# A change to a kernel

A Trainium2 kernel in raw Bass. Each change is traced through the code before it is run; then its result is given, and at the end why.

## The inputs

From the reference program:

~~~python
D_MODEL = 1024
BATCH = 1
SEQ = 512
DEPTH = 1
GRID_W = 64
D_MIX = D_MODEL
EPS = 1e-6
CONV_W = 256
CONV_K = 3
NA_HEADS = 4
NA_DH = 64
NA_W = NA_HEADS * NA_DH
NA_KH = 8
NA_KW = 16
GDN_HEADS = 4
GDN_DK = 128
GDN_DV = 128
GDN_W = GDN_HEADS * GDN_DV
GDN_CONV_K = 3
GDN_CHUNK = 64
GDN_QKV = 2 * GDN_HEADS * GDN_DK + GDN_W
IN_SPLITS = (CONV_W, CONV_W, CONV_W, NA_W, NA_W, NA_W, GDN_QKV, GDN_W, 2 * GDN_HEADS, 2 * GDN_HEADS)
D_IN = 3 * CONV_W + 3 * NA_W + GDN_QKV + GDN_W + 4 * GDN_HEADS
N_GROUPS = 4
EXPERTS_PER_GROUP = 8
N_EXPERTS = N_GROUPS * EXPERTS_PER_GROUP
TOP_K = 2
D_EXPERT = 512
MOE_BLOCK = 256
CHUNK = 64
GM_BLOCK = 128
GM_GROUP_DIM = 128
GM_WIDTH = D_MODEL
GM_GROUPS = GM_WIDTH // GM_GROUP_DIM
HG_DK = 128
HG_DV = 128
HG_HEADS = D_MODEL // 128
HG_KWIDTH = HG_HEADS * HG_DK
HG_WIDTH = HG_HEADS * HG_DV
HG_CHUNK = 16
D_FF = -((-8 * D_MODEL) // (3 * 256)) * 256
PLE_DIM = 256
ALPHA = (2.0 * DEPTH) ** 0.25
BETA = (8.0 * DEPTH) ** -0.25
def setup_inputs(seed=0):
    out = dict(first_inputs(seed))
    for name, value in second_inputs(seed + 1).items():
        if name != "x":
            out[name + "_2"] = value
    for name, value in third_inputs(seed + 2).items():
        if name != "x":
            out[name + "_3"] = value
    return out
def setup_inputs(seed=0):
    import zlib
    import numpy as np
    out = dict(_drawn_inputs(seed))
    spreads = {}
    factors = {'gdn_norm_w': 2.909,
     'router_group_b': 4.058,
     'router_expert_b': 3.47,
     'post_norm1_3': 8.0,
     'conv_b_3': 2.783,
     'conv_ln_g_3': 2.692,
     'conv_b_out_3': 2.743,
     'lambda_q1_3': 8.0,
     'lambda_k1_3': 6.316,
     'head_norm_3': 3.004,
     'pre_norm2_3': 2.756}
    for name, (base, spread) in spreads.items():
        noise = np.random.default_rng([zlib.crc32(name.encode()), seed]).standard_normal(out[name].shape)
        drawn = base * np.exp(spread * noise) if base else spread * noise
        out[name] = __import__('jax').numpy.asarray(drawn.astype(out[name].dtype))
    for name, factor in factors.items():
        out[name] = (out[name] * factor).astype(out[name].dtype)
    return out
~~~

## The kernel

This version passes the check below. Parts that the changes do not touch are left out, as marked.

~~~python
from contextlib import ExitStack
import concourse.bass as bass
from concourse import mybir
ALU = mybir.AluOpType
ACT = mybir.ActivationFunctionType
AX_X = mybir.AxisListType.X
F32 = mybir.dt.float32
R = mybir.dt.float32r
I32 = mybir.dt.int32
U32 = mybir.dt.uint32
P = 128
T = 512
TT = T // P
D = 1024
KD = D // P
# ... lines 16 to 18 left out
NA_H, NA_DH, GRID, NA_ROWS = 4, 64, 64, 8
RPB_H, RPB_W = 15, 31
# ... lines 21 to 57 left out
NORMS = ("n1", "n2", "n3", "ln0", "ln1", "ln2", "pre1", "conv_ln", "post1", "pre2", "post2")
SHIFTED = ("n1", "n2", "ln0", "ln1", "ln2", "pre1", "conv_ln", "pre2")
CENTERED = ("ln0", "ln1", "ln2", "conv_ln")
# ... lines 61 to 97 left out
def plan(w):
    layers, order = {}, []
    def layer(name, mat, pieces, tiles):
        view = mat.rearrange("(k p) n -> p k n", p=P)
        gs = []
# ... lines 103 to 179 left out
        g.index, g.slot, g.load, g.held = i, slot, loads[slot], held[slot]
        g.also = None
        held[slot], slot = g, (slot + 1) % places
        g.first_tile = tile
# ... lines 184 to 191 left out
def build(nc, w, out):
    L, order = plan(w)
    ctx = ExitStack()
    with ctx:
        sems = {}
        def sem(name):
            if name not in sems:
                sems[name] = ctx.enter_context(nc.semaphore(name))
            return sems[name]
        def signal(name):
            return sem(CHAIN_OF[name][0])
        def seen(name, value):
            chain, base = CHAIN_OF[name]
            return sem(chain), base + value
# ... lines 206 to 241 left out
        def col(name, j=0, n=1):
            return vecs[:, COL[name] + j:COL[name] + j + n]
# ... lines 244 to 266 left out
                pe.wait_ge(sem("tile_read"), tile - 3)
        def ring_tile(g):
            return ring[:, g.slot, 0:g.kt * g.cols].rearrange("p (k n) -> p k n", k=g.kt)
        def project(pe, gs, rhs, first=None):
            for g in gs:
                weights_here(pe, g)
                for m in range(g.tiles):
                    tile = g.first_tile + m
                    bank_free(pe, tile)
                    for k in range(g.kt):
                        if first and g is gs[0] and m == 0:
                            first(k)
# ... lines 279 to 288 left out
        def project_deep(pe, gs, rhs):
            at, k_at = 0, 0
            for g in gs:
# ... lines 292 to 305 left out
        class Slice:
            def __init__(self, g, m=None, k0=None):
                self.g, self.m, self.k0 = g, m, k0
                self.first = not m and not k0
                self.free = self.before = None
            def raw(self):
                t = ring_tile(self.g)
                return t[:, :, self.m * P:(self.m + 1) * P] if self.k0 is None else t[:, self.k0:self.k0 + 2, :]
# ... lines 314 to 321 stand in the diff
            return slices
        def tile_slices(*gs):
            slices = []
            for g in gs:
                for m in range(g.tiles):
                    slices.append(Slice(g, m=m))
                    slices[-1].free = ("tile_ready", g.first_tile + m + 1)
            return number(slices)
        def deep_slices(*gs):
            slices = []
            for g in gs:
                for k0 in range(0, g.kt, 2):
                    s = Slice(g, k0=k0)
                    if k0 + 2 < g.kt:
                        used_count[0] += 1
                        s.free = ("slice_used", used_count[0])
                    else:
                        s.free = g.release
                    slices.append(s)
            return number(slices)
        def split_high(act, s, high, rhs=None, rhs_high=None):
            if s.before:
                act.wait_ge(sem(s.before.free[0]), s.before.free[1])
            if s.first:
                act.wait_ge(sem(f"ring_loaded{s.g.slot}"), 16 * s.g.load)
            if rhs is not None:
                act.activation(parts(rhs_high(s.q % 2)), rhs, ACT.Copy)
            act.activation(parts(s.shaped(high(s.q % 2))), s.raw(), ACT.Copy).then_inc(sem("split_high"), 1)
        def split_low(eng, s, high, rhs=None, rhs_high=None, rhs_low=None):
            eng.wait_ge(sem("split_high"), s.q + 1)
# ... lines 352 to 358 stand in the diff
            return pe.matmul(out, parts(w_low), parts(r_high), start=False, stop=stop)
# ... lines 360 to 366 stand in the diff
                        pe.wait_ge(*ready(k))
                    out = bank[tile % 4][:]
                    pe.matmul(out, parts(w_high[:, k, :]), parts(r_high(k)), start=(k == 0), stop=False)
                    pe.matmul(out, parts(s.raw()[:, k, :]), parts(r_high(k)), start=False, stop=False)
            for i, s in enumerate(slices):
                tile, w_high = s.g.first_tile + s.m, s.shaped(high(s.q % 2))
                for k in range(s.g.kt):
                    if i == 0:
                        first(k)
# ... lines 376 to 385 stand in the diff
                    if i == 0 and first:
                        first(k)
                    mm = three_passes(pe, bank[tile % 4][:], w_high[:, k, :], s.raw()[:, k, :], r_high(k), r_low(k),
                                      k == 0, k == g.kt - 1)
                    if k == 1 and between:
# ... lines 391 to 402 stand in the diff
                    c = slice(t * P, (t + 1) * P)
                    for k in range(2):
                        if g is slices[0].g and t == 0:
                            first(s.k0 + k)
                        mm = three_passes(pe, bank[(g.first_tile + t) % 4][:], l_high(s.k0 + k)[:, c],
                                          l_low(s.k0 + k)[:, c], s.shaped(high(s.q % 2))[:, k, :], s.raw()[:, k, :],
# ... lines 409 to 412 left out
                    mm.then_inc(sem(s.free[0]), 1)
        def project_deep_split(pe, slices, high, r_high, r_low, start=True):
# ... lines 415 to 421 stand in the diff
                    c = slice(m * P, (m + 1) * P)
                    for k in range(2):
                        t = slice(k * T, (k + 1) * T)
                        mm = three_passes(pe, bank[(g.first_tile + m) % 4][:], s.shaped(high(s.q % 2))[:, k, c],
                                          s.raw()[:, k, c], r_high(s.q % 2)[:, t], r_low(s.q % 2)[:, t],
# ... lines 427 to 432 left out
        def high_of(act, dst, src):
            return act.activation(parts(dst), src, ACT.Copy)
        def low_of(dve, t, high):
            return dve.tensor_tensor(parts(t), t, parts(high), ALU.subtract)
        def read_tile(eng, tile, first=False):
            eng.wait_ge(sem("tile_ready"), tile + 1)
            if first and tile:
                eng.wait_ge(sem("tile_read"), tile)
            return bank[tile % 4]
        def tiles_of(*gs):
            return [g.first_tile + m for g in gs for m in range(g.tiles)]
        def norm_at(n, what, v):
            shifted = [m for m in NORMS if m in SHIFTED]
            centered = [m for m in NORMS if m in CENTERED]
            rows_ = [m for m in NORMS if m != "n3"]
            among, per = {"squared": (NORMS, KD), "summed": (NORMS, KD), "std": (NORMS, 1), "rstd": (NORMS, 1),
                          "scaled": (rows_, KD), "out": (shifted, KD), "mean": (centered, 1),
                          "centered": (centered, KD)}[what]
            return sem(f"norm_{what}"), among.index(n) * per + v
# ... lines 452 to 454 left out
        def norm_mean(pe, k, src):
            mm = pe.matmul(bank[5][:], sq("mean"), src(k), start=(k == 0), stop=(k == KD - 1))
            if k == KD - 1:
                mm.then_inc(sem("norm_mean"), 1)
        def norm_sum(pe, n, k, squares):
            pe.wait_ge(*norm_at(n, "squared", k + 1))
            pe.matmul(bank[4][:], sq("mean"), squares(k % 2), start=(k == 0),
                      stop=(k == KD - 1)).then_inc(sem("norm_summed"), 1)
        def norm_mean_pe(pe, src, ready=()):
            for s, v in ready:
                pe.wait_ge(s, v)
            for k in range(KD):
                norm_mean(pe, k, src)
        def norm_pe(pe, n, src, squares, ready=(), mean=True):
            if n in CENTERED and mean:
                norm_mean_pe(pe, src, ready)
            for k in range(KD):
                norm_sum(pe, n, k, squares)
        def norm_square(eng, n, k, src, squares):
            if k >= 2:
                eng.wait_ge(*norm_at(n, "summed", k - 1))
# ... lines 476 to 480 left out
        def norm_root(act, n, rstd, e, src=None):
            act.wait_ge(*norm_at(n, "summed", KD))
            act.activation(rstd, bank[4][:] if src is None else src, ACT.Ln, bias=e).then_inc(sem("norm_std"), 1)
            act.wait_ge(*norm_at(n, "std", 1))
            act.activation(rstd, rstd, ACT.Exp, scale=-0.5).then_inc(sem("norm_rstd"), 1)
        def norm_act(act, n, src, squares, rstd, e, shift=None, dst=None, ready=(), func=ACT.Identity,
                     high=None, between=None, each=None, squared=False, var=None, also=None, begin=None):
            for s, v in ready:
                act.wait_ge(s, v)
            act.preload_act_table_set("natural_log_exp_and_others")
            for k in range(KD) if not squared else ():
                if n in CENTERED:
                    act.wait_ge(*norm_at(n, "centered", k + 1))
# ... lines 494 to 496 left out
            if between:
                between()
# ... lines 499 to 503 left out
            if n in SHIFTED:
                for k in range(KD):
                    act.wait_ge(*norm_at(n, "scaled", k + 1))
                    out = parts(high(k)) if high else dst(k)
                    act.activation(out, dst(k), func, bias=shift(k)).then_inc(sem("norm_out"), 1)
# ... lines 509 to 512 left out
        def norm_dve(dve, n, src, rstd, gain, dst, xc=None, ready=(), between=None,
# ... lines 514 to 516 left out
            if n in CENTERED:
                dve.wait_ge(*norm_at(n, "mean", 1))
# ... lines 519 to 526 left out
            dve.wait_ge(*norm_at(n, "rstd", 1))
# ... lines 528 to 537 left out
        Hn = lambda k: h[:, k, :]
        W = lambda i: A[:, i, :]
# ... lines 540 to 544 left out
        def setup_act(act):
# ... lines 546 to 549 left out
            act.activation(small[:, 4:12], col("c", 0, 8), ACT.Silu).then_inc(signal("cond"), 1)
            act.activation(small[:, 86:94], col("c_3", 0, 8), ACT.Silu).then_inc(signal("cond3"), 1)
        def bias_loads(sp):
            for half in range(2):
                dst = bias[64 * half:64 * half + 64, :, 64 * half:64 * half + RPB_H * GRID]
                sp.dma_start(dst, w["na_bias"]).then_inc(sem("bias_in"), 16)
# ... lines 556 to 579 left out
            dve.wait_ge(sem("tile_read"), g.first_tile + 1)
# ... lines 581 to 597 left out
            dve.tensor_copy(mod_raw[:, j:j + 4], b[:, 0:4]).then_inc(sem("tile_read"), 1)
            dve.wait_ge(sem("tile_read"), g.first_tile + 1)
# ... lines 600 to 619 left out
        def ada_act(act, g, first=False):
            b = read_tile(act, g.first_tile, first)
            j = 4 * (g.c0 // 512)
            act.activation(mod_raw[:, j:j + 4], b[:, 0:4], ACT.Copy).then_inc(sem("tile_read"), 1)
# ... lines 624 to 628 left out
                dve.wait_ge(sem("tile_read"), g.first_tile + 1)
# ... lines 630 to 648 left out
        gdn_slices = tile_slices(*(L[f"gdn_in{i}"][0] for i in range(3)))
        kv_slices = number([Slice(kv, m=m) for m in range(2)])
        value_slices = number([ValueSlice(kv, m=2, k0=k0) for k0 in (0, 4)])
        xq_slices, cc_slices, z_slices = tile_slices(*L["xq_in"]), tile_slices(*L["cc_in"]), tile_slices(*L["z_in"])
# ... lines 653 to 666 left out
        def in_project(pe, slices):
            for s in slices:
                project_split(pe, [s], in_high(s), in_x_high, Hn)
        def in_pe(pe):
            project_begin(pe, gdn_slices[:2], lambda slot: A[:, 2 * slot:2 * slot + 2, :].rearrange("p a n -> p (a n)"),
                          in_x_high, Hn, lambda k: norm_at("n1", "out", k + 1),
# ... lines 673 to 687 left out
            pe.wait_ge(sem("tile_read"), g.first_tile + 1)
# ... lines 689 to 692 left out
            in_project(pe, kv_slices[1:])
            for t in range(TT):
                tile, c = kv.first_tile + 2 + t, slice(t * P, (t + 1) * P)
# ... lines 696 to 702 stand in the diff
                mm.then_inc(sem("tile_ready"), 1)
            sum_pe(pe, L["ada7"][0])
            gdn_gates_pe(pe)
# ... lines 706 to 719 left out
        def in_act(act):
            def silu(j):
                act.wait_ge(*seen("gdn_conved", j + 1))
                act.activation(W(12 + j), W(44 + j % 2), ACT.Silu).then_inc(signal("gdn_silu"), 1)
# ... lines 724 to 734 left out
                act.activation(W(12 + j), b[:], ACT.Copy).then_inc(sem("tile_read"), 1)
# ... lines 736 to 741 left out
            act.activation(ab_rows, b[0:16, :], ACT.Copy).then_inc(sem("tile_read"), 1)
            b = read_tile(act, kv.first_tile)
            act.activation(W(8), b[:], ACT.Copy).then_inc(sem("tile_read"), 1)
# ... lines 745 to 749 left out
            act.activation(W(9), b[:], ACT.Copy).then_inc(sem("tile_read"), 1)
# ... lines 751 to 753 left out
                act.activation(nv[:, t, :], b[:, 0:256], ACT.Copy).then_inc(sem("tile_read"), 1)
# ... lines 755 to 757 left out
            for i, (dst, tile) in enumerate(zip((4, 5, 6, 7, 0, 1, 2, 3), tiles_of(*L["xq_in"], *L["cc_in"]))):
# ... lines 759 to 763 left out
                act.activation(W(dst), b[:], ACT.Copy).then_inc(sem("tile_read"), 1)
            ada_act(act, L["ada9"][0])
            for j, tile in enumerate(tiles_of(*L["z_in"])):
# ... lines 767 to 769 left out
                act.activation(W(24 + j), b[:], ACT.Silu).then_inc(sem("tile_read"), 1)
        def conv3(dve, step, dst, src, taps):
            step(dve.tensor_scalar(dst, src, taps(1), None, ALU.mult))
            step(dve.scalar_tensor_tensor(dst[:, 1:T], src[:, 0:T - 1], taps(0), dst[:, 1:T], ALU.mult, ALU.add))
            return dve.scalar_tensor_tensor(dst[:, 0:T - 1], src[:, 1:T], taps(2), dst[:, 0:T - 1], ALU.mult, ALU.add)
# ... lines 775 to 777 left out
        def in_low(dve, k):
            dve.wait_ge(*norm_at("n1", "out", k + 1))
            dve.scalar_tensor_tensor(parts(Hn(k)), Hn(k), mod[:, k:k + 1], parts(in_x_high(k)), ALU.add,
                                     ALU.subtract).then_inc(sem("in_low"), 1)
        def in_dve(dve):
# ... lines 783 to 788 left out
            for j, tile in enumerate(gdn_tiles):
# ... lines 790 to 795 left out
                dve.wait_ge(sem("tile_read"), tile + 1)
                if j >= 2:
                    dve.wait_ge(*seen("gdn_silu", j - 1))
                conv3(dve, step, W(44 + j % 2), W(12 + j),
                      lambda i, j=j: col("gdn_conv_w", 12 * i + j)).then_inc(signal("gdn_conved"), 1)
# ... lines 801 to 814 left out
                dve.wait_ge(sem("tile_read"), L["cc_in"][0].first_tile + 4)
# ... lines 816 to 857 left out
            pe.wait_ge(sem("tile_read"), L["xq_in"][0].first_tile + 4)
            scores(0)
            pe.wait_ge(sem("tile_read"), L["z_in"][0].first_tile + 4)
# ... lines 861 to 1147 left out
        def inverse_dve(dve, b, d, k, step):
# ... lines 1149 to 1162 left out
            else:
                dst = {8: s(S_NEAR_T), 9: s(S_2T), 10: own(W(36 + 4 * d + b))}[k]
# ... lines 1165 to 1350 left out
        def out_pe(pe):
            project_split(pe, out_slices, out_high, mixed_high, lambda k: W(MIXED[k]),
                          first=lambda k: pe.wait_ge(sem("mixed_split"), k + 1),
                          behind=lambda k: norm_sum(pe, "n2", k, TMP))
# ... lines 1355 to 1359 left out
                act.wait_ge(sem("tile_read"), L["out"][0].first_tile + j + 1)
# ... lines 1361 to 1367 left out
                    .then_inc(sem("tile_read"), 1)
# ... lines 1369 to 1419 left out
        def tokens_pe(pe):
            pe.wait_ge(sem("route_in"), 32)
            for k in range(KD):
                pe.wait_ge(*norm_at("n2", "out", k + 1))
# ... lines 1424 to 1733 left out
                dve.tensor_scalar(gain_mean(k), sq("mean"), col("final_norm_w", k), None, ALU.mult)
# ... lines 1735 to 1773 left out
        def moe_act(act):
# ... lines 1775 to 1781 left out
            def silu(i):
                act.wait_ge(sem("moe_gated"), i + 1)
                act.wait_ge(sem("moe_hid"), i + 1)
                act.activation(gate_act, bank[4][:], ACT.Silu).then_inc(sem("moe_silu"), 1)
# ... lines 1786 to 1799 left out
        def combine_pe(pe):
# ... lines 1801 to 1803 left out
            mm.then_inc(sem("norm_mean"), 1)
# ... lines 1805 to 1809 left out
        def sum_apart(pe, n, squares, out):
            for k in range(KD):
                pe.wait_ge(*norm_at(n, "squared", k + 1))
# ... lines 1813 to 1818 left out
        def n3_ln0_act(act):
            act.preload_act_table_set("natural_log_exp_and_others")
            for k in range(KD):
                act.wait_ge(*norm_at("ln0", "centered", k + 1))
# ... lines 1823 to 1828 left out
        TMP = lambda i: W(44 + i)
# ... lines 1830 to 1879 left out
        def block1_act(act):
            setup_act(act)
            norm_act(act, "n1", X, n1_sq, n1_r, eps, shift=lambda k: mod[:, k:k + 1], dst=Hn,
                     high=in_x_high, begin=lambda: in_begin_act(act), ready=((sem("x_in"), 16), seen("small_set", 1)))
# ... lines 1884 to 1946 left out
        def block1_pool(pool):
# ... lines 1948 to 1967 left out
        def block2_loads(act):
            act.wait_ge(*norm_at("n3", "squared", 1))
# ... lines 1970 to 2004 left out
        def gmlp_pe(pe):
# ... lines 2006 to 2021 left out
            project_split(pe, wa_slices, gm_high, y_high, lambda k: W(8 + k),
                          first=lambda k: pe.wait_ge(sem("y_a_split"), k + 1))
# ... lines 2024 to 2033 left out
                    dve.tensor_tensor(v_tok(t)[:, c], b[:], row2(3)[:, c], ALU.add).then_inc(sem("tile_read"), 1)
# ... lines 2035 to 2060 left out
            dve.wait_ge(sem("tile_read"), L["u2"][-1].first_tile + 4)
# ... lines 2062 to 2075 left out
                dve.wait_ge(sem("tile_read"), tile + 1)
# ... lines 2077 to 2084 left out
        def gmlp_act(act):
# ... lines 2086 to 2089 left out
                    act.wait_ge(sem("tile_read"), g.first_tile + t + 1)
                    v = v_tok(t)[:, 512 * j:512 * j + 512]
                    act.activation(v, v, ACT.Gelu_apprx_tanh).then_inc(signal("v_gelu"), 1)
            for j, tile in enumerate(tiles_of(*L["u2"])):
                split_high(act, gm_slices[10 + j], gm_high)
                b = read_tile(act, tile, j == 0)
                act.activation(W(8 + j), b[:], ACT.Gelu_apprx_tanh, bias=col("b_in_2", j)).then_inc(sem("tile_read"), 1)
# ... lines 2097 to 2105 left out
                act.activation(W(j), b[:], ACT.Copy).then_inc(sem("tile_read"), 1)
# ... lines 2107 to 2113 left out
                    .then_inc(sem("tile_read"), 1)
# ... lines 2115 to 2136 left out
        def lb_dve(dve):
            dve.tensor_tensor(small[:, 152:160], col("hg_lb_logits_2", 0, 8), col("hg_lb_logits_2", 8, 8),
                              ALU.subtract).then_inc(signal("lb_diff"), 1)
            dve.tensor_scalar(neg_bf, col("b_in_2", 24, 8), -1.0, None, ALU.mult).then_inc(signal("lb_diff"), 1)
# ... lines 2141 to 2145 left out
        def hg_in_act(act):
# ... lines 2147 to 2149 left out
            for j, tile in enumerate(tiles_of(*L["f2"])):
# ... lines 2151 to 2153 left out
                act.activation(W(16 + j), b[:], ACT.Sigmoid, bias=col("b_in_2", 24 + j)).then_inc(sem("tile_read"), 1)
# ... lines 2155 to 2157 left out
            for j, tile in enumerate(tiles_of(*L["q2"])):
                split_high(act, fqi_slices[10 + j], fqi_high)
                b = read_tile(act, tile)
                act.activation(W(24 + j), b[:], ACT.Silu, bias=col("b_in_2", 16 + j)).then_inc(sem("tile_read"), 1)
# ... lines 2162 to 2167 left out
                dve.wait_ge(sem("tile_read"), tile + 1)
# ... lines 2169 to 2180 left out
                    dve.tensor_tensor(i_tok(t)[:, c], b[:], bias_i[:, c], ALU.add).then_inc(sem("tile_read"), 1)
# ... lines 2182 to 2187 left out
            dve.wait_ge(sem("tile_read"), L["i2"][-1].first_tile + 4)
# ... lines 2189 to 2200 left out
            pe.wait_ge(sem("tile_read"), L["wo2"][0].first_tile + k + 1)
            norm_mean(pe, k, X)
        def hg_pe(pe):
            project_split(pe, fq_slices, fqi_high, X, Hn, first=lambda k: pe.wait_ge(*seen("x0_moved", k + 1)))
# ... lines 2205 to 2237 left out
            def head_of(j):
                def between(i):
# ... lines 2240 to 2245 left out
            def sums_of(m):
                def between(i):
# ... lines 2248 to 2259 left out
            project_split(pe, wb_slices, wbo_high, lambda k: W(8 + k), lambda k: W(24 + k),
                          first=lambda k: pe.wait_ge(sem("y_b_split"), k + 1))
            project_split(pe, wo_slices, wbo_high, lambda k: W(16 + k), W,
                          first=lambda k: pe.wait_ge(sem("merged_split"), k + 1), behind=lambda k: wo_mean(pe, k))
# ... lines 2264 to 2345 left out
                dve.tensor_tensor(W(16 + j), W(16 + j), b[:], ALU.mult).then_inc(sem("tile_read"), 1)
                dve.wait_ge(sem("tile_read"), tile + 1)
# ... lines 2348 to 2355 left out
                dve.scalar_tensor_tensor(X(j), X(j), ALPHA, b[:], ALU.mult, ALU.add).then_inc(sem("tile_read"), 1)
        def hg_act(act):
# ... lines 2358 to 2375 left out
            for j, tile in enumerate(tiles_of(*L["g2"])):
# ... lines 2377 to 2387 left out
                act.activation(h[:, j, :], b[:], ACT.Identity, bias=col("b_in_2", 40 + j)).then_inc(sem("tile_read"), 1)
# ... lines 2389 to 2404 left out
            act.wait_ge(sem("tile_read"), L["g2"][-1].first_tile + 4)
            for j in range(HH):
                act.activation(h[:, j, :], h[:, j, :], ACT.Silu).then_inc(sem("hg_gates"), 1)
            for j, tile in enumerate(tiles_of(*L["gb2"])):
                b = read_tile(act, tile)
                act.activation(W(16 + j), b[:], ACT.Sigmoid, bias=col("b_in_2", 56 + j)).then_inc(sem("tile_read"), 1)
# ... lines 2411 to 2470 left out
        def ffn2_act(act):
            for j, tile in enumerate(tiles_of(*L["pg2"])):
                split_high(act, ffn_slices[j + 2], ffn_high)
                b = read_tile(act, tile, j == 0)
                act.activation(W(22 + j), b[:], ACT.Sigmoid, bias=col("b_ple_gate_2", j)).then_inc(sem("tile_read"), 1)
                act.wait_ge(*seen("x1_split", j + 1))
                act.activation(X(j), X(j), ACT.Identity, bias=col("ln1_b_2", j)).then_inc(sem("x1_shifted"), 1)
# ... lines 2478 to 2482 left out
            for n, i in enumerate(FFN):
                for j, tile in enumerate(tiles_of(*L[f"fg{i}"])):
# ... lines 2485 to 2487 left out
                    act.activation(W(at), b[:], ACT.Silu).then_inc(sem("tile_read"), 1)
# ... lines 2489 to 2500 left out
                    act.wait_ge(sem("tile_read"), up_tiles[-1] + 1)
# ... lines 2502 to 2511 left out
            dve.scalar_tensor_tensor(X(j), X(j), ALPHA, b[:], ALU.mult, ALU.add).then_inc(sem("tile_read"), 1)
        def down_add(dve, j):
            dve.wait_ge(sem("tile_read"), L["down2"][2 if j < 4 else 5].first_tile + j % 4 + 1)
# ... lines 2515 to 2521 left out
                dve.tensor_tensor(W(22 + j), W(22 + j), b[:], ALU.mult).then_inc(sem("tile_read"), 1)
# ... lines 2523 to 2538 left out
                    dve.tensor_tensor(W(at), W(at), b[:], ALU.mult).then_inc(sem("tile_read"), 1)
# ... lines 2540 to 2568 left out
        def block2_act(act):
# ... lines 2570 to 2581 left out
            norm_act(act, "ln1", X, TMP, ln1_rstd, ln_eps, shift=lambda k: col("ln1_b_2", k), dst=X, high=Hn)
            ffn2_act(act)
            act.wait_ge(sem("tile_ready"), L["down2"][-1].first_tile + 4)
            for s in in3_slices[:2]:
                split_high(act, s, in3_high)
            norm_act(act, "ln2", X, TMP, W(46), ln_eps, shift=lambda k: col("ln2_b_2", k), dst=X)
        def block2_dve(dve):
            lb_dve(dve)
            step = ordered(dve, "ln0_dve")
            for i in range(4):
                dve.wait_ge(*norm_at("n3", "squared", 2 * i + 2))
                dve.tensor_tensor(n3_square(2 * i), n3_square(2 * i), n3_square(2 * i + 1), ALU.add)                    .then_inc(sem("n3_paired"), 1)
            def centre(k):
                return dve.scalar_tensor_tensor(X(k), X(k), col("final_norm_w", k), bank[5][:], ALU.mult, ALU.subtract)
            def variance():
                dve.wait_ge(*norm_at("n3", "rstd", 1))
# ... lines 2598 to 2600 left out
                dve.wait_ge(*norm_at("ln0", "summed", KD))
                dve.tensor_tensor(W(46), bank[4][:], square3, ALU.mult).then_inc(sem("norm_var"), 1)
            def x0_split(k):
                dve.wait_ge(*norm_at("ln0", "out", k + 1))
                dve.scalar_tensor_tensor(parts(x0_low(k)), X(k), col("ln0_b_2", k), parts(x0_high(k)), ALU.add,
                                         ALU.subtract).then_inc(signal("x0_split"), 1)
            norm_dve(dve, "ln0", X, W(46), lambda k: col("ln0_g_2", k), X, xc=X,
                     ready=(norm_at("n3", "squared", KD),), centre=centre, between=variance,
# ... lines 2609 to 2612 left out
            def x1_low(k):
                dve.wait_ge(*norm_at("ln1", "out", k + 1))
                dve.scalar_tensor_tensor(parts(x_low(k)), X(k), col("ln1_b_2", k), parts(Hn(k)), ALU.add,
# ... lines 2616 to 2619 left out
            norm_dve(dve, "ln1", X, ln1_rstd, lambda k: col("ln1_g_2", k), X, xc=X, between=ffn_first, also=x1_low)
            ffn2_dve(dve)
            norm_dve(dve, "ln2", X, W(46), lambda k: col("ln2_g_2", k), X, xc=X)
        def block2_sync(sp):
            sp.wait_ge(sem("moe_written"), 1)
            load_weights(sp, order[L["v2"][0].index:])
# ... lines 2626 to 2640 left out
        rope_tiles = tiles_of(*L["q3"], *L["k3"])
        def lam_dve(dve):
# ... lines 2643 to 2650 left out
            dve.wait_ge(*seen("lam_exp", 1))
            step(dve.tensor_tensor(neg_lam, lam_sum[:, 1:2], lam_sum[:, 0:1], ALU.subtract))
            step(dve.tensor_scalar(neg_lam, neg_lam, -LAM_INIT, None, ALU.add))
            step(dve.tensor_scalar(scaled_head, col("head_norm_3"), 1.0 - LAM_INIT, None, ALU.mult))
            step(dve.tensor_tensor(gain1, mod[:, 16:24], col("post_norm1_3", 0, 8), ALU.mult))
            step(dve.tensor_tensor(gain2, mod[:, 40:48], col("post_norm2_3", 0, 8), ALU.mult))
        glu_slices = tile_slices(*(L[f"{n}3{i}"][0] for i in range(2) for n in ("ub", "ua")))
# ... lines 2658 to 2663 stand in the diff
        in3_x_high = lambda k: ring[:, 3, k * T:(k + 1) * T]
        conv_sq, conv_r = (lambda i: ring[:, 2, (4 + i) * T:(5 + i) * T]), ring[:, 2, 6 * T:7 * T]
        co_slices, wo3_slices = tile_slices(*L["co3"]), tile_slices(*L["wo3"])
# ... lines 2667 to 2673 left out
        def in3_pe(pe):
            project_begin(pe, glu_slices[:2], in3_high, in3_x_high, Hn, lambda k: norm_at("pre1", "out", k + 1),
                          lambda k: pe.wait_ge(*seen("h3_in_split", k + 1)))
            project_split(pe, glu_slices[2:], in3_high, in3_x_high, Hn)
            def rotate(n):
                pe.wait_ge(sem("tile_read"), rope_tiles[n] + 1)
                if n == 0:
                    pe.wait_ge(sem("tables_in"), 32)
                if n >= 2:
                    pe.wait_ge(*seen("roped", n - 1))
                pe.matmul(bank[4 + n % 2][:], sq("rope_rot"), W(14 + n % 2), start=True, stop=True)\
                    .then_inc(signal("rope_rotated"), 1)
            for n, s in enumerate(q_slices + k_slices):
                project_split(pe, [s], in3_high, in3_x_high, Hn,
                              between=(lambda n=n: rotate(n - 1)) if n else None)
# ... lines 2689 to 2698 stand in the diff
                    split_high(act, in3_slices[n + 2], in3_high)
            for i in range(2):
                for m, tile in enumerate(tiles_of(*L[f"ub3{i}"])):
                    split_next(8 * i + m)
                    b = read_tile(act, tile, m == 0)
                    act.activation(W(glu_gate[4 * i + m]), b[:], ACT.Sigmoid).then_inc(sem("tile_read"), 1)
                for m in range(4):
                    split_next(8 * i + 4 + m)
            act.dma_start(cos, w["tables"][0]).then_inc(sem("tables_in"), 16)
            act.dma_start(sin, w["tables"][1]).then_inc(sem("tables_in"), 16)
            for n, tile in enumerate(rope_tiles):
                split_next(16 + n)
                b = read_tile(act, tile, n == 0)
                if n >= 2:
                    act.wait_ge(*seen("roped", n - 1))
                act.activation(W(14 + n % 2), b[:], ACT.Copy).then_inc(sem("tile_read"), 1)
            for j, g in enumerate(L["v3"]):
                for i in range(3):
                    split_next(32 + 4 * j + i)
                for t in range(TT):
                    b = read_tile(act, g.first_tile + t)
                    act.activation(v3_tok(t)[:, 512 * j:512 * j + 512], b[:], ACT.Copy).then_inc(sem("tile_read"), 1)
                split_next(32 + 4 * j + 3)
            act.wait_ge(*seen("roped", 2 * KD))
            for j, tile in enumerate(tiles_of(*L["ag3"])):
                split_next(40 + j)
                b = read_tile(act, tile)
                act.activation(W(8 + j), b[:], ACT.Sigmoid).then_inc(sem("tile_read"), 1)
            def cg_read(j):
                b = read_tile(act, L["cg3"][0].first_tile + j)
                act.wait_ge(*seen("u_conved", j + 1))
                act.activation(W(j), b[:], ACT.Sigmoid).then_inc(sem("tile_read"), 1)
            for j in range(6):
                split_next(48 + j)
                cg_read(j)
            def last_two():
# ... lines 2735 to 2741 stand in the diff
            ua_tiles = tiles_of(*L["ua30"], *L["ua31"])
            done = [0]
            def conv(n):
                for at in range(done[0], min(done[0] + n, TAPS)):
                    c, i = divmod(at, CONV3)
                    u, y = W(c), W(16 + c)
                    tap = col("conv_w_3", 8 * (CONV3 - 1 - i) + c)
                    if i == 0:
                        dve.wait_ge(sem("tile_read"), ua_tiles[c] + 1)
                        ins = dve.tensor_scalar(y, u, tap, col("conv_b_3", c), ALU.mult, ALU.add)
                    else:
                        ins = dve.scalar_tensor_tensor(y[:, i:T], u[:, 0:T - i], tap, y[:, i:T], ALU.mult, ALU.add)
                    if i < CONV3 - 1:
                        step(ins)
# ... lines 2756 to 2788 stand in the diff
                     lambda k: W(16 + k), xc=lambda k: W(16 + k))
        CO_COUNT = [0 if u < 3 else 2 if 5 <= u <= 7 else 1 for u in range(len(dunits))]
# ... lines 2791 to 2796 left out
        MERGED3_AT = [3 * DIFF_H + 3, 3 * DIFF_H + 4, 3 * DIFF_H + 5]
        assert CO_UNIT[3] < MERGED3_AT[0] and CO_UNIT[5] < MERGED3_AT[1] and CO_UNIT[6] < MERGED3_AT[2]
# ... lines 2799 to 2806 stand in the diff
                if u >= 2:
                    pe.wait_ge(*seen("diff_exp", 2 * (u - 1)))
# ... lines 2809 to 2820 left out
                mm.then_inc(signal("diff_turned"), 1)
            def co_piece(n):
# ... lines 2823 to 2829 stand in the diff
                    if n < 4:
                        pe.wait_ge(sem("conv_split"), k + 1)
# ... lines 2832 to 2846 left out
            def back(q):
# ... lines 2848 to 2850 left out
                for i in range(2):
                    for k in range(4):
                        mm = pe.transpose(head(bank[2 + i][:], k),
                                          att_rows(q)[:, (4 * i + k) * P:(4 * i + k + 1) * P], sq("ident"))
# ... lines 2855 to 2860 stand in the diff
                if CO_PIECES[u]:
                    co_piece(CO_PIECES[u][0])
# ... lines 2863 to 2877 left out
        def diff_act(act):
# ... lines 2879 to 2911 left out
            for u in range(len(dunits)):
# ... lines 2913 to 2917 left out
                for k in range(2 * u, min(2 * u + 2, KD)):
                    act.wait_ge(*norm_at("conv_ln", "out", k + 1))
# ... lines 2920 to 2925 left out
                if u - 1 in MERGED3_AT:
                    merged_high(act, MERGED3_AT.index(u - 1))
# ... lines 2928 to 2931 left out
        def diff_dve(dve):
            step = ordered(dve, "diff_dve")
            def co_read(j):
                dve.wait_ge(sem("tile_ready"), L["co3"][0].first_tile + j + 1)
                dve.scalar_tensor_tensor(W(j), bank[1][:], col("conv_b_out_3", j), W(j), ALU.add, ALU.mult)\
                    .then_inc(sem("tile_read"), 1)
            def merge(n):
                dve.wait_ge(*seen("att", (24, 24, 24, 24, 28, 32)[n]))
                dve.wait_ge(sem("tile_read"), L["co3"][0].first_tile + (4, 6, 7, 8, 8, 8)[n])
# ... lines 2941 to 3021 left out
        def out3_pe(pe):
            project_split(pe, wo3_slices, coo_high, lambda k: W(8 + k), W,
                          first=lambda k: pe.wait_ge(sem("merged3_split"), 5 + k // 4),
                          behind=lambda k: norm_sum(pe, "post1", k, TMP))
# ... lines 3026 to 3041 left out
                act.activation(W(32 + 4 * half + j), b[:], ACT.Copy).then_inc(sem("tile_read"), 1)
        def ff2_squares(act):
            for j, tile in enumerate(tiles_of(*L["ff2"])[:4]):
                act.wait_ge(sem("tile_read"), tile + 1)
# ... lines 3046 to 3055 left out
                act.activation(W(16 + j), b[:], ACT.Copy).then_inc(sem("tile_read"), 1)
# ... lines 3057 to 3070 left out
                act.wait_ge(sem("tile_read"), tile + 1)
# ... lines 3072 to 3080 left out
        def out3_dve(dve):
# ... lines 3082 to 3084 left out
            dve.wait_ge(sem("tile_read"), L["wo3"][-1].first_tile + 4)
            def x_att(k):
                dve.wait_ge(*norm_at("post1", "scaled", k + 1))
# ... lines 3088 to 3091 left out
            def h3_low(k):
                dve.wait_ge(*norm_at("pre2", "out", k + 1))
# ... lines 3094 to 3096 left out
            norm_dve(dve, "pre2", X, W(46), lambda k: mod[:, 32 + k:33 + k], Hn, between=ff1_first, also=h3_low)
            for j, tile in enumerate(tiles_of(*L["ff1"])):
                b = read_tile(dve, tile, j == 0)
                dve.tensor_scalar(W(j), b[:], 0.0, None, ALU.max).then_inc(sem("tile_read"), 1)
# ... lines 3101 to 3107 left out
            dve.wait_ge(sem("tile_read"), L["ff2"][-1].first_tile + 4)
            def x_done(k):
                dve.wait_ge(*norm_at("post2", "scaled", k + 1))
                dve.tensor_tensor(X(k), X(k), W(32 + k), ALU.add).then_inc(signal("x_done"), 1)
            norm_dve(dve, "post2", lambda k: W(32 + k), W(46), lambda k: gain2[:, k:k + 1], lambda k: W(32 + k), also=x_done)
        def block3_pe(pe):
            norm_pe(pe, "pre1", X, TMP)
# ... lines 3115 to 3117 left out
        def block3_act(act):
            norm_act(act, "pre1", X, TMP, W(46), eps, shift=lambda k: mod[:, k:k + 1], dst=Hn, squared=True,
                     high=in3_x_high)
# ... lines 3121 to 3123 left out
        def block3_dve(dve):
            for k in range(KD):
                dve.wait_ge(*norm_at("ln2", "out", k + 1))
                norm_square(dve, "pre1", k, X(k), TMP)
            def in3_first():
                for s in in3_slices[:2]:
                    split_low(dve, s, in3_high)
            def h3_low(k):
                dve.wait_ge(*norm_at("pre1", "out", k + 1))
                dve.scalar_tensor_tensor(parts(Hn(k)), Hn(k), mod[:, k:k + 1], parts(in3_x_high(k)), ALU.add,
                                         ALU.subtract).then_inc(signal("h3_in_split"), 1)
            norm_dve(dve, "pre1", X, W(46), lambda k: mod[:, 8 + k:9 + k], Hn, between=in3_first, also=h3_low)
# ... lines 3136 to 3157 left out
                    .then_inc(sem("stored"), 16)
            sp.wait_ge(sem("stored"), 16 * 2 * TT)
        sync_program = (block1_sync, block2_sync, final_sync)
# ... lines 3161 to 3167 stand in the diff
            for f in sync_program:
                f(sp)
        @block.tensor
# ... lines 3171 to 3182 left out
        def _(pool):
            for f in pool_program:
                f(pool)
def squares():
# ... lines 3187 to 3197 left out
    m = {
        "ident": s == c, "ones": s >= 0 * c, "mean": (s >= 0 * c) / D,
# ... lines 3200 to 3207 left out
def window_mask():
    import numpy as np
    c, k = np.arange(GRID)[:, None], np.arange(GRID)[None, :]
    first = np.clip(c - 8, 0, GRID - 16)
    return np.tile(np.where((k >= first) & (k < first + 16), 0.0, -BIG).astype(np.float32), (2, 1))
# ... lines 3213 to 3229 left out
def swapped_heads(w3):
    import numpy as np
    cols = np.arange(w3.shape[1])
    for first in (2048 + 512, 3072 + 512):
        cols[first:first + 512] = cols[first:first + 512].reshape(4, 2, 64)[:, ::-1].reshape(-1)
# ... lines 3235 to 3263 left out
~~~

## The check

Each version is built for the chip and then run in the instruction-level simulator with its race detector on. The run must end, and the outputs must be finite and agree with the reference within bounds. A version can fail by a data race, a semaphore race, a deadlock, NaN or inf, wrong values, a read of memory that it has not written, or a refusal by the build. The simulator fills memory that was never written with NaN and refuses most reads of bytes that still belong to an earlier tile.

## Change 1, to the kernel above

~~~diff
--- before.py
+++ after.py
@@ -314,8 +314,11 @@
             def shaped(self, buf):
                 return buf.rearrange("p (k n) -> p k n", k=self.g.kt if self.k0 is None else 2)
         split_count, used_count = [0], [0]
+        lows = {"split_low": 0}
         def number(slices):
             for i, s in enumerate(slices):
+                lows["split_low"] += 1
+                s.low = ("split_low", lows["split_low"])
                 s.q = split_count[0]
                 s.before = slices[i - 2] if i >= 2 else None
                 split_count[0] += 1
@@ -352,7 +355,7 @@
             if rhs is not None:
                 eng.tensor_tensor(parts(rhs_low(s.q % 2)), rhs, parts(rhs_high(s.q % 2)), ALU.subtract)
             eng.tensor_tensor(parts(s.raw()), s.raw(), parts(s.shaped(high(s.q % 2))), ALU.subtract)\
-                .then_inc(sem("split_low"), 1)
+                .then_inc(sem(s.low[0]), 1)
         def three_passes(pe, out, w_high, w_low, r_high, r_low, start, stop):
             pe.matmul(out, parts(w_high), parts(r_low), start=start, stop=False)
             pe.matmul(out, parts(w_high), parts(r_high), start=False, stop=False)
@@ -360,7 +363,7 @@
         def project_begin(pe, slices, high, r_high, r_low, ready, first):
             for i, s in enumerate(slices):
                 tile, w_high = s.g.first_tile + s.m, s.shaped(high(s.q % 2))
-                pe.wait_ge(sem("split_low"), s.q + 1)
+                pe.wait_ge(sem(s.low[0]), s.low[1])
                 bank_free(pe, tile)
                 for k in range(s.g.kt):
                     if i == 0:
@@ -376,10 +379,10 @@
                     mm = pe.matmul(bank[tile % 4][:], parts(w_high[:, k, :]), parts(r_low(k)), start=False,
                                    stop=(k == s.g.kt - 1))
                 mm.then_inc(sem("tile_ready"), 1)
-        def project_split(pe, slices, high, r_high, r_low, first=None, between=None, behind=None):
+        def project_split(pe, slices, high, r_high, r_low, first=None, between=None, behind=None, among=None):
             for i, s in enumerate(slices):
                 g, tile = s.g, s.g.first_tile + s.m
-                pe.wait_ge(sem("split_low"), s.q + 1)
+                pe.wait_ge(sem(s.low[0]), s.low[1])
                 bank_free(pe, tile)
                 w_high = s.shaped(high(s.q % 2))
                 for k in range(g.kt):
@@ -391,12 +394,14 @@
                         between()
                     if k == 5 and behind and i:
                         behind(i - 1)
+                    if among:
+                        among(i, k)
                 mm.then_inc(sem("tile_ready"), 1)
         def project_tokens_split(pe, slices, high, l_high, l_low, first):
             for i, s in enumerate(slices):
                 g = s.g
                 ends = s.k0 + 2 == g.kt
-                pe.wait_ge(sem("split_low"), s.q + 1)
+                pe.wait_ge(sem(s.low[0]), s.low[1])
                 for t in range(TT):
                     if s.k0 == 0:
                         bank_free(pe, g.first_tile + t)
@@ -415,7 +420,7 @@
             for s in slices:
                 g = s.g
                 ends = g.tiles > 0 and s.k0 + 2 == g.kt
-                pe.wait_ge(sem("split_low"), s.q + 1)
+                pe.wait_ge(sem(s.low[0]), s.low[1])
                 for m in range(4):
                     if start:
                         bank_free(pe, g.first_tile + m)
@@ -696,7 +701,7 @@
                 bank_free(pe, tile)
                 for k in range(KD):
                     s = value_slices[k // 4]
-                    pe.wait_ge(sem("split_low"), s.q + 1)
+                    pe.wait_ge(sem(s.low[0]), s.low[1])
                     mm = three_passes(pe, bank[tile % 4][:, 0:256], in_x_high(k)[:, c], Hn(k)[:, c],
                                       s.shaped(in_high(s)(0))[:, k % 4, :], s.raw()[:, k % 4, :],
                                       k == 0, k == KD - 1)
@@ -2658,6 +2663,9 @@
         q_slices, k_slices, v3_slices = tile_slices(*L["q3"]), tile_slices(*L["k3"]), deep_slices(*L["v3"])
         ag_slices, cg_slices = tile_slices(*L["ag3"]), tile_slices(*L["cg3"])
         in3_slices = glu_slices + q_slices + k_slices + v3_slices + ag_slices + cg_slices
+        lows["split_low"] -= len(in3_slices) - 4
+        for i, s in enumerate(in3_slices[4:]):
+            s.low = ("pool_low", i + 1)
         for i, s in enumerate(in3_slices):
             s.before = in3_slices[i - 2] if i >= 2 else None
         in3_high = lambda slot: ring[:, 2, 2 * T * slot:2 * T * (slot + 1)]
@@ -2689,10 +2697,18 @@
             rotate(2 * KD - 1)
             project_tokens_split(pe, v3_slices, in3_high, in3_x_high, Hn, lambda k: None)
             project_split(pe, ag_slices, in3_high, in3_x_high, Hn)
-            project_split(pe, cg_slices[:6], in3_high, in3_x_high, Hn)
-            norm_mean_pe(pe, lambda k: W(16 + k), ready=(seen("u_conved", KD),))
-            project_split(pe, cg_slices[6:], in3_high, in3_x_high, Hn)
-            norm_pe(pe, "conv_ln", None, conv_sq, mean=False)
+            def conv_mean(c):
+                if c == 0:
+                    pe.wait_ge(*seen("roped", 2 * KD))
+                pe.wait_ge(*seen("u_conved", c + 1))
+                norm_mean(pe, c, lambda k: W(16 + k))
+            def conv_sums(i, k):
+                if (i, k) in CONV_MEAN_AT:
+                    conv_mean(CONV_MEAN_AT.index((i, k)))
+                if i == 6:
+                    norm_sum(pe, "conv_ln", k, conv_sq)
+            project_split(pe, cg_slices, in3_high, in3_x_high, Hn, among=conv_sums)
+        CONV_MEAN_AT = ((0, 3), (0, 6), (1, 3), (1, 6), (2, 3), (2, 6), (3, 2), (3, 5))
         def in3_act(act):
             def split_next(n):
                 if n + 2 < len(in3_slices):
@@ -2735,7 +2751,8 @@
                 cg_read(6)
                 cg_read(7)
             norm_act(act, "conv_ln", lambda k: W(16 + k), conv_sq, conv_r, eps,
-                     shift=lambda k: col("conv_ln_b_3", k), dst=lambda k: W(16 + k), func=ACT.Silu, between=last_two)
+                     shift=lambda k: col("conv_ln_b_3", k), dst=lambda k: W(16 + k), func=ACT.Silu)
+            last_two()
         TAPS = KD * CONV3
         def in3_dve(dve):
             step = ordered(dve, "in3_dve")
@@ -2756,33 +2773,26 @@
                     else:
                         ins.then_inc(signal("u_conved"), 1)
                 done[0] = min(done[0] + n, TAPS)
-            def split_next(n):
-                if n + 2 < len(in3_slices):
-                    split_low(dve, in3_slices[n + 2], in3_high)
+            for s in in3_slices[2:4]:
+                split_low(dve, s, in3_high)
             for i in range(2):
                 for m in range(4):
-                    split_next(8 * i + m)
                     if i:
                         conv(6)
                 for m, tile in enumerate(tiles_of(*L[f"ua3{i}"])):
-                    split_next(8 * i + 4 + m)
                     b = read_tile(dve, tile, m == 0)
                     c = 4 * i + m
                     dve.tensor_tensor(W(c), b[:], W(glu_gate[c]), ALU.mult).then_inc(sem("tile_read"), 1)
                     conv(5)
             for n, tile in enumerate(rope_tiles):
                 raw, dst, t = W(14 + n % 2), W(24 + n), W(10 + n % 2)
-                split_next(16 + n)
                 dve.wait_ge(sem("tile_read"), tile + 1)
                 dve.wait_ge(sem("tables_in"), 32)
                 step(dve.tensor_tensor(dst, raw, cos, ALU.mult))
-                conv(4)
+                conv(5)
                 dve.wait_ge(*seen("rope_rotated", n + 1))
                 step(dve.tensor_tensor(t, bank[4 + n % 2][:], sin, ALU.mult))
                 dve.tensor_tensor(dst, dst, t, ALU.add).then_inc(signal("roped"), 1)
-            for n in range(32, len(in3_slices)):
-                split_next(n)
-                conv(6)
             conv(TAPS)
             dve.wait_ge(*seen("u_conved", KD))
             norm_dve(dve, "conv_ln", lambda k: W(16 + k), conv_r, lambda k: col("conv_ln_g_3", k),
@@ -2799,8 +2809,8 @@
         branch = lambda n: A[:, 0:8, :][:, COLS3[n][0], COLS3[n][1]]
         attended = lambda n: A[:, 8:16, :][:, COLS3[n][0], COLS3[n][1]]
         def diff_pe(pe):
-            pe.wait_ge(sem("tile_read"), L["cg3"][-1].first_tile + 4)
-            pe.wait_ge(*norm_at("conv_ln", "scaled", KD))
+            pe.wait_ge(*norm_at("conv_ln", "std", 1))
+            pe.wait_ge(*norm_at("conv_ln", "centered", KD))
             def scores(u):
                 q, i = dunits[u]
                 n = P * (q + 1)
@@ -2823,7 +2833,7 @@
                 s, k0 = co_slices[n // 4], 2 * (n % 4)
                 tile = s.g.first_tile + s.m
                 if k0 == 0:
-                    pe.wait_ge(sem("split_low"), s.q + 1)
+                    pe.wait_ge(sem(s.low[0]), s.low[1])
                     pe.wait_ge(sem("tile_read"), tile)
                 w_high = s.shaped(coo_high(s.q % 2))
                 for k in (k0, k0 + 1):
@@ -2855,6 +2865,7 @@
                     mm.then_inc(signal("diff_back"), 1)
             scores(0)
             scores(1)
+            pe.wait_ge(sem("tile_read"), L["cg3"][-1].first_tile + 4)
             for u in range(len(dunits)):
                 if u + 2 < len(dunits):
                     scores(u + 2)
@@ -3161,7 +3172,10 @@
         tensor_program = (block1_pe, block2_pe, block3_pe, final_pe)
         scalar_program = (block1_act, block2_act, block3_act, final_act)
         vector_program = (block1_dve, block2_dve, block3_dve)
-        pool_program = (block1_pool,)
+        def block3_pool(pool):
+            for s in in3_slices[4:]:
+                split_low(pool, s, in3_high)
+        pool_program = (block1_pool, block3_pool)
         block = ctx.enter_context(nc.Block())
         @block.sync
         def _(sp):
~~~

### Trace

1. Hunks in order.
 - `number` gives each slice `s.low`, from a running count in `lows`.
 - `split_low` increments `s.low[0]`.
 - Five projection routines and the value loop wait on `s.low`.
 - `project_split` gains `among(i, k)`.
 - `in3_slices[4:]` move to semaphore `pool_low`, and the `split_low` count drops by `len - 4`.
 - `in3_pe` puts the conv mean (bank 5) and conv square sums (bank 4) inside the cg projection.
 - `in3_act` moves `last_two` after `norm_act`.
 - `in3_dve` keeps only the splits of slices 2 and 3, and `conv(4)` becomes `conv(5)`.
 - `diff_pe` starts on `std` and `centered`; the cg `tile_read` wait goes behind `scores(1)`. Its `co_piece` waits on `s.low`.
 - `block3_pool` splits slices 4 onward.

2. Semaphore values. Before in3, `lows` and `split_count` rise together, so `low = q + 1`, the old value. Let B be the count before `glu_slices`. The lists hold 16 glu, 8 q, 8 k, 8 v3 (`32 + 4*j + i`, two groups of four), 8 ag and 8 cg slices: 56. Slices 0..3 keep B+1..B+4. The count reaches B+56 and drops by 52 to B+4, so the first co slice waits for B+5. Vector's increments are slices 0, 1 (`in3_first`), then 2, 3, so B+4 is reached. Pool slices get `pool_low` 1..52, all raised by one engine in order. No printed routine still waits on `split_low` by `q + 1`.

3. Can ScalarE overwrite a high buffer that Pool still reads? Slice 6 reuses slice 4's buffer. `split_high` waits for `s.before.free`, slice 4's `tile_ready`. TensorE issues that tile only after `pool_low >= 1`, which fires on Pool's completion. For v3 the free signal is `slice_used` or `g.release`, also raised by matmuls behind the same wait. Slice 55 waits on cg5, slice 53. The buffer is covered throughout.

4. The raw slice is written in place by Pool. It first waits `split_high >= q + 1`, so ScalarE's read has completed; TensorE reads it only behind `pool_low`. A later ring load behind tile release follows TensorE and thus Pool. The Trainium skill warns that successive Pool instructions do not synchronise its cores; each slice here is elementwise on the same partitions, and no Pool instruction reads an earlier one's output. Both operands are in `ring`, SBUF, so the ban on Pool touching PSUM is respected.

5. Do the removed Vector waits protect something else? The ua loop still has `read_tile`, and with `m == 0` it waits `tile_read >= tile`, so all four gates are written. ScalarE's first rope read likewise waits for the ua reads before W(14) is overwritten. Each rope trip keeps `tile_read`, `tables_in`, `rope_rotated`. Splits 2 and 3 need ScalarE's highs, which wait for tiles 0 and 1; those need only the earlier splits and norm. No cycle forms.

6. Tap counts. The ua loop asks for 4*5 + 4*(6+5) = 64 taps. The rope loop asks for 16*5 = 80, so 144 are requested before `conv(TAPS)` drains whatever remains; `CONV3` is on a left-out line. The `min` bounds it. All ua tiles have been read by Vector before the rope loop, so extra taps there wait on nothing outstanding.

7. Bank 5 and the mean. `rotate(15)` writes bank 5, and Vector reads it for `roped`. `conv_mean(0)`, at (0,3), waits `seen("roped", 16)`, then `u_conved` 1. A middle call, index 4 at (2,3), waits 5; the last, index 7 at (3,5), waits 8 and raises `norm_mean`. All eight positions are distinct, so each mean matmul occurs once, start at 0 and stop at 7. cg tiles use banks 0..3, so their accumulation groups are untouched.

8. Can TensorE stall at slice 6 for ever? After its k=0 passes it waits `squared` 1. That needs ScalarE past `cg_read(5)`, whose tile is complete before slice 6 begins. It also needs Vector's centering, which follows `norm_mean` from slice 3. `split_next(53)` has already made slice 55's high before `cg_read(5)`. Square k=2 waits for `summed` 1, already issued at k=0; square 7 follows `summed` 6. At k=7 the eighth sum lets ScalarE take the root. Slice 7 needs bank readers only through cg3, already done. The chain runs on, with `last_two` reading cg6 and cg7 afterwards.

9. Square storage: `in3_high` takes ring slot 2 columns 0..2047; `conv_sq` takes 2048..3071 and `conv_r` 3072..3583. The now concurrent matmuls on slices 6, 7 and the norm do not overlap there.

10. Does starting `diff_pe` early collide in PSUM? `std` is raised by the `Ln` that reads bank 4, and `centered` 8 by the last read of bank 5. Unread cg6 and cg7 remain in banks 0..3. The scores' bank line is left out. Printed uses: co in bank 1, `back` in banks 2 and 3; `diff_exp 2*(u-1)` shows two exponentials per unit and two units of slack, four banks. That fits 4..7, with 6 and 7 idle in in3. Printed lines show no score write into 0..3, and the tile wait precedes the loop holding the other uses. Roped q and k were already waited for in step 7.

11. Could W(6) or W(7) be consumed before its gate is written, now that `last_two` comes after the norm outputs? `co_read` multiplies W(j) but waits for co `tile_ready`; TensorE issues co pieces only after the cg `tile_read` wait, so those sigmoids are complete. `cg_read` itself waits for `u_conved`, so the old u is done with. Outputs at W(16+k) are disjoint from W(0..7).

12. Does an early norm output let someone overwrite `Hn` or `in3_x_high` while TensorE does cg7? ScalarE's diff work follows `last_two`, hence cg7's `tile_ready`. Vector's diff body is mostly left out; its printed `co_read` and `merge` sit behind TensorE. Nothing printed shows an early write. `tile_read` order stays ScalarE through cg7, then Vector co, by TensorE's wait.

13. Forecast: no certain fault emerges. The riskiest access is the early scores beside unread cg banks; `norm_at("conv_ln", "std", 1)` and `centered` KD close banks 4 and 5, and the moved `tile_read` wait closes the low banks. Residual doubt lies in the hidden score and diff lines. The version should pass.

Verdict before the run: it passes the check (chance of passing: 80 in 100).

### Result

The version passed the check. It also gave the right result on a Trainium2 chip.

## Why change 1 passed

A near version deadlocked:

~~~text
DeadlockException: Deadlock detected!
simulate(): machine quiescent with 54 timeline(s) still parked — deadlock:
  core 0 I-10504: parked on SemWait { wait: SyncWait { sync_type: semaphore, id: 130, ant_name: Some("norm_squared"), wait_mode: sem_ge_imm, wait_value: Some(57), wait_reg: None }, receive_overhead_ns: 29 }
  core 0 I-15198: parked on SemWait { wait: SyncWait { sync_type: semaphore, id: 107, ant_name: Some("tile_ready"), wait_mode: sem_ge_imm, wait_value: Some(270), wait_reg: None }, receive_overhead_ns: 8 }
~~~

From that version to this one (the hunks that bear on the fault; 4 others are left out):

~~~diff
--- before.py
+++ after.py
@@ -2707,5 +2706,5 @@
                 if (i, k) in CONV_MEAN_AT:
                     conv_mean(CONV_MEAN_AT.index((i, k)))
-                if i == 5:
+                if i == 6:
                     norm_sum(pe, "conv_ln", k, conv_sq)
             project_split(pe, cg_slices, in3_high, in3_x_high, Hn, among=conv_sums)
~~~

The easiest place to break is the square sums moved inside the cg projection. `norm_sum` makes TensorE wait for `norm_squared`, and ScalarE makes those squares only after the `range(6)` loop, that is, after `cg_read(5)`. cg tile 5's `tile_ready` is raised after its whole k loop. `if i == 6:` puts the first such wait behind that increment, and slice 7's high part is already made by `split_next(53)`.

The near version had `if i == 5:`. `conv_ln` is entry 7 of `NORMS`, with eight counts each, so the message's `norm_squared` 57 is its first square: 7*8 + 1. TensorE likely parks there at k = 0 of cg slice 5, before raising that slice's `tile_ready`. ScalarE likely waits for exactly that increment, `tile_ready` 270. It meets it first in `split_high` of slice 55, whose `before` is slice 53 (cg5), and would meet the same value again in `cg_read(5)`. Each waits for the other.

The four other hunks are not printed here; the line `if i == 5:` is enough by itself to make the cycle. The cycle comes from the code; the message names the semaphores and values but not the engines.

The trace in hindsight. The forecast was right. Step 8 decided it: the squares need ScalarE past `cg_read(5)`, whose tile is complete before slice 6 begins. That is exactly the margin the near version lost. Step 1 miscounts: four projection routines wait on `s.low` (`project_begin`, `project_split`, `project_tokens_split` and `project_deep_split`), besides the value loop and `co_piece`; the slip does not affect the forecast. Recounts agree: 56 slices, `pool_low` 1 to 52, 144 requested taps, slot 2 columns 2048 to 3583.

Step 10 rested partly on a guess, scores in banks 4 to 7, because the bank line is left out; step 12 rested on the omitted diff lines. The simulator pass shows no conflict there that its checks found, and the chip run gave the right result. Neither run shows which banks the scores use.

To carry over. When a norm's matmuls are moved inside a projection loop, check that the values they wait for do not depend on the completion signal of the slice still being computed, including through the split of the slice two places later.
